# A change to a kernel

A Trainium2 kernel in raw Bass for eight cores. Each change is traced through the code before it is run; then its result is given, and at the end why.

## The inputs

From the reference program:

~~~python
D_MODEL = 1024
BATCH = 1
SEQ = 1024
DEPTH = 1
HEAD_DIM = 64
SWA_Q_HEADS = 8
SWA_KV_HEADS = 2
SWA_GROUP = SWA_Q_HEADS // SWA_KV_HEADS
WINDOW = 128
BLOCK = 128
FOX_HEADS = 8
ROPE_THETA = 10000.0
SWA_Q_W = SWA_Q_HEADS * HEAD_DIM
SWA_KV_W = SWA_KV_HEADS * HEAD_DIM
FOX_W = FOX_HEADS * HEAD_DIM
MIX_WIDTH = SWA_Q_W + FOX_W
IN_PROJ_W = SWA_Q_W + 2 * SWA_KV_W + 3 * FOX_W + FOX_HEADS
PEER_HEADS = 8
PEER_N_KEYS = 128
PEER_N_EXPERTS = PEER_N_KEYS ** 2
PEER_QUERY_DIM = 256
PEER_HALF = PEER_QUERY_DIM // 2
PEER_TOPK = 16
PEER_CHUNK = 128
PLE_DIM = 256
RMS_EPS = 1e-6
kernel_name = "hymba_swa_fox_peer_layer"
_drawn_inputs = setup_inputs
def setup_inputs(seed: int = 0) -> dict:
    key = jax.random.key(seed)
    ks = jax.random.split(key, 20)
    f32 = jnp.float32
    D = D_MODEL
    def nrm(k, shape, scale):
        return jax.random.normal(k, shape, f32) * scale
    def gain(k, shape):
        return 1.0 + 0.02 * jax.random.normal(k, shape, f32)
    return {
        "x": jax.random.normal(ks[0], (BATCH, SEQ, D), f32),
        "p": jax.random.normal(ks[1], (DEPTH, BATCH, SEQ, PLE_DIM), f32),
        "norm_mix_g": gain(ks[2], (DEPTH, D)),
        "w_in": nrm(ks[3], (DEPTH, D, IN_PROJ_W), D ** -0.5),
        "b_forget": jax.random.uniform(ks[4], (DEPTH, FOX_HEADS), f32, 1.0, 4.0),
        "sinks": nrm(ks[5], (DEPTH, SWA_Q_HEADS), 0.5),
        "g_out_a": gain(ks[6], (DEPTH, SWA_Q_W)),
        "g_out_b": gain(ks[7], (DEPTH, FOX_W)),
        "w_out": nrm(ks[8], (DEPTH, MIX_WIDTH, D), MIX_WIDTH ** -0.5),
        "norm_ffn_g": gain(ks[9], (DEPTH, D)),
        "w_query": nrm(ks[10], (DEPTH, D, PEER_HEADS * PEER_QUERY_DIM), D ** -0.5),
        "sub_keys": nrm(ks[11], (DEPTH, 2, PEER_N_KEYS, PEER_HALF), PEER_HALF ** -0.5),
        "expert_u": nrm(ks[12], (DEPTH, PEER_N_EXPERTS, D), D ** -0.5),
        "expert_v": nrm(ks[13], (DEPTH, PEER_N_EXPERTS, D), PEER_HEADS ** -0.5),
        "norm_ple_g": gain(ks[14], (DEPTH, D)),
        "w_ple_gate": nrm(ks[15], (DEPTH, D, D), D ** -0.5),
        "w_ple_proj": nrm(ks[16], (DEPTH, PLE_DIM, D), PLE_DIM ** -0.5),
        "norm_final_g": gain(ks[17], (D,)),
    }
def setup_inputs(seed=0):
    import zlib
    import numpy as np
    out = dict(_drawn_inputs(seed))
    spreads = {}
    factors = {'sinks': 7.428,
     'g_out_a': 10.719,
     'g_out_b': 11.135,
     'norm_ffn_g': 10.625,
     'norm_ple_g': 64.0,
     'norm_final_g': 8.299}
    for name, (base, spread) in spreads.items():
        noise = np.random.default_rng([zlib.crc32(name.encode()), seed]).standard_normal(out[name].shape)
        drawn = base * np.exp(spread * noise) if base else spread * noise
        out[name] = __import__('jax').numpy.asarray(drawn.astype(out[name].dtype))
    for name, factor in factors.items():
        out[name] = (out[name] * factor).astype(out[name].dtype)
    return out
~~~

## The kernel

This version passes the check below. Parts that the changes do not touch are left out, as marked.

~~~python
from contextlib import ExitStack
import numpy as np
import concourse.bass as bass
from concourse import mybir
F32 = mybir.dt.float32
F32R = mybir.dt.float32r
BF16 = mybir.dt.bfloat16
U32 = mybir.dt.uint32
ACT = mybir.ActivationFunctionType
ALU = mybir.AluOpType
AX = mybir.AxisListType
NCORES = 8
P = 128
# ... lines 14 to 16 left out
D = 1024
DC = D // P
HALF = 512
HEAD = 64
SWA_HEADS, SWA_KV, FOX_HEADS = 8, 2, 8
PAIRS = 4
# ... lines 23 to 29 left out
PEER_HEADS, KEYS, TOPK = 8, 128, 16
SEL = PEER_HEADS * TOPK
# ... lines 32 to 36 left out
def spread(ap, at, n):
    shape = list(ap.shape)
    return ap.unsqueeze(at).broadcast_to(shape[:at] + [n] + shape[at:])
def joined(ap):
    return ap.rearrange("p a b -> p (a b)")
class Tools:
    def __init__(self, nc):
        self.nc, self.held = nc, []
    def sem(self, name):
        self.held.append(self.nc.alloc_semaphore(name=name))
        return self.held[-1]
# ... lines 48 to 53 left out
    def sb(self, ctx, name, shape, dt=F32, side="left"):
        return ctx.enter_context(self.nc.sbuf_tensor(name, shape, dt, side=side))
    def ps(self, ctx, name, shape, dt=F32):
        return ctx.enter_context(self.nc.psum_tensor(name, shape, dt))
class Chain:
    def __init__(self, engine, sem):
        self.engine, self.sem, self.n = engine, sem, 0
# ... lines 61 to 64 left out
def three_passes(pe, out, lhs_hi, lhs_lo, rhs_hi, rhs_lo, first=True, last=True):
# ... lines 66 to 68 left out
class Pieces:
    VALUES, QUERIES, KEYS = range(0, DC), range(DC, 2 * DC), range(2 * DC, 2 * DC + PAIRS)
    N = KEYS.stop
    RAW, SLOTS = 5, 3
    def __init__(self, tl, first, ctx, d):
# ... lines 74 to 78 left out
        self.loaded = first.sems("piece_loaded", self.N - 1) + [tl.sem("piece_last_loaded")]
# ... lines 80 to 86 left out
        self.raw = tl.sb(self.raw_ctx, "piece_raw", [P, self.RAW, D], F32, "right")
# ... lines 88 to 109 left out
    def load(self, sp, p):
        if self.RAW <= p < self.N - 1:
            self.wait_split(sp, p - self.RAW)
        sp.dma_start(self.held(p), self.source(p)).then_inc(self.loaded[p], 16)
    def gain_keys(self, pool, p):
        pool.wait_ge(self.loaded[p], 16)
        rows = self.held(p).rearrange("p (k f) -> p k f", k=DC)
        pool.tensor_tensor(rows, rows, spread(self.gain[:], 2, P), ALU.mult).then_inc(self.gained, 1)
    def split_hi(self, act, p):
        act.wait_ge(self.loaded[p], 16)
        if p >= DC + self.SLOTS:
            act.wait_ge(self.used, p - DC - self.SLOTS + 1)
        if p in self.KEYS:
            act.wait_ge(self.gained, p - self.KEYS.start + 1)
            act.copy(self.parts(p)[0], self.held(p)).then_inc(self.hi_ready, 1)
        else:
            act.mul(self.parts(p)[0], self.held(p), self.row_gain(p)).then_inc(self.hi_ready, 1)
    def split_lo(self, engine, p):
        hi, lo = self.parts(p)
        engine.wait_ge(self.hi_ready, p + 1)
        if p in self.KEYS:
            q = engine.tensor_tensor(lo, self.held(p), hi.bitcast(F32), ALU.subtract)
        else:
            q = engine.scalar_tensor_tensor(out=lo, in0=self.held(p), scalar=self.row_gain(p), in1=hi.bitcast(F32),
                                            op0=ALU.mult, op1=ALU.subtract)
        q.then_inc(self.last_lo_ready if p == self.N - 1 else self.lo_ready, 1)
# ... lines 136 to 139 left out
def values_and_queries(nc, tl, d, const, banks, h, v, swa_k, queries, xt_hi, xt_lo, rstd, pieces):
# ... lines 141 to 147 left out
    with ExitStack() as ctx:
# ... lines 149 to 180 left out
        def _(sp):
# ... lines 182 to 208 left out
            sp.dma_start(const["ident"][:], d["ident"][:, :]).then_inc(ident_loaded, 16)
            sp.wait_ge(ident_loaded, 16)
        @block.scalar
        def _(act):
            def hi(i):
                act.wait_ge(xt_loaded[i], 16)
                act.copy(xt_hi[:, :, cols(i)], xt_in[:, i % XT]).then_inc(hi_ready, 1)
            def stats(i):
# ... lines 217 to 223 left out
                act.activation(root[:, t:t + 1], ssq[:, t:t + 1], ACT.Sqrt, scale=1.0 / D,
# ... lines 225 to 244 left out
            for p in range(EARLY.stop, pieces.KEYS.start + pieces.SLOTS):
                pieces.split_hi(act, p)
        @block.vector
        def _(dve):
            def lo(i):
                dve.wait_ge(hi_ready, i + 1)
                dve.tensor_tensor(xt_lo[:, :, cols(i)], xt_in[:, i % XT], xt_hi[:, :, cols(i)].bitcast(F32),
                                  ALU.subtract).then_inc(lo_ready, 1)
# ... lines 253 to 256 left out
            def keep(i):
# ... lines 258 to 261 left out
                if t >= PREV:
                    dve.tensor_scalar(v[:, t, 0:V_FOX], o[:, 0, 0:V_FOX], rstd[:, t:t + 1], None, ALU.mult)
                    dve.tensor_scalar(swa_k[:, t - PREV, :], o[:, 1, V_PART:V_PART + P], rstd[:, t:t + 1], None, ALU.mult)
                keep_fox_values(dve, v, rstd, t, joined(o)).then_inc(out_read, 1)
            def split(which):
                for p in which:
                    pieces.split_lo(dve, p)
# ... lines 269 to 285 left out
            split(range(EARLY.stop, pieces.KEYS.start))
            dve.wait_ge(pieces.used, DC)
            dve.tensor_scalar(queries[:], joined(out[Q_TURN % OUTS]), rstd[:, OWN:OWN + 1], None, ALU.mult) \
                .then_inc(out_read, 1)
            split(pieces.KEYS[:pieces.SLOTS])
            keep(NB - 2)
        @block.gpsimd
        def _(pool):
# ... lines 294 to 296 left out
            for p in pieces.KEYS[:pieces.SLOTS]:
                pieces.gain_keys(pool, p)
        @block.tensor
        def _(pe):
            def bank_free(turn):
                if turn >= OUTS:
                    pe.wait_ge(out_read, turn - OUTS + 1)
# ... lines 304 to 318 left out
            def own_queries():
                bank_free(Q_TURN)
                for k in range(DC):
                    pieces.wait_split(pe, DC + k)
                    w = pieces.parts(DC + k)
                    for n in range(2):
                        now = slice(n * HALF, (n + 1) * HALF)
                        q = three_passes(pe, out[Q_TURN % OUTS][:, n, :], xt_hi[:, k, cols(0)], xt_lo[:, k, cols(0)],
                                         w[0][:, now], w[1][:, now], k == 0, k == DC - 1)
# ... lines 328 to 338 left out
def keys_and_decay(nc, tl, ctx, d, const, banks, xt_hi, xt_lo, rstd, v, swa_k, queries, pieces, att, scratch):
# ... lines 340 to 352 left out
    z, z_neg, neg_abs, e, soft, low, log_f, after = (
        tl.sb(ctx, f"kd_{n}", [P, NB, FOX_HEADS])
        for n in ("z", "z_neg", "neg_abs", "e", "soft", "low", "log_f", "after"))
# ... lines 356 to 362 left out
    turned = banks["turned"][:].rearrange("p (a c) t -> p a c t", a=2)
# ... lines 364 to 383 left out
    turned_ready = tl.sem("kd_turned_ready")
# ... lines 385 to 392 left out
    def halves(u):
        return slice(u * HEAD, (u + 1) * HEAD)
    def heads_of(kind, part, u, half):
        if kind == SWA:
            return att["swa_q_" + part][halves(half), u * PAIRS:(u + 1) * PAIRS, :]
        return att["fox_q_" + part][halves(half), :, :].rearrange("p (c u) t -> p c u t", u=2)[:, :, u, :]
# ... lines 399 to 405 left out
    def keep_head_lo(dve, c, u):
        k = att["fox_k"][2 * c + u]
        dve.tensor_tensor(k[halves(1 - u), :], keys_f32[halves(u), :], k[halves(u), :].bitcast(F32),
                          ALU.subtract).then_inc(lo_read, 1)
    def keep_head_hi(act, c, u):
        act.copy(att["fox_k"][2 * c + u][halves(u), :], keys_f32[halves(u), :]).then_inc(hi_read, 1)
# ... lines 412 to 418 left out
    def sync(sp):
        pieces.load(sp, pieces.N - 1)
        for to, src in ((bias, d["b_forget"].partition_broadcast(P)), (later, d["later"][:, :]),
# ... lines 422 to 425 left out
            sp.dma_start(to[:], src).then_inc(small_loaded, 16)
        sp.wait_ge(filled, 3)
        sp.wait_ge(parts_ready, 1)
        for rows, n, part in ((att["key_rows"], 0, key_hi), (att["key_rows"], 1, key_lo),
                              (query_rows, 2, query_hi), (query_rows, 3, query_lo)):
            sp.dma_start(rows[n * FOX_HEADS:(n + 1) * FOX_HEADS, :].bitcast(F32), part[:].bitcast(F32)) \
                .then_inc(placed, 16)
        sp.wait_ge(placed, 64)
    def scalar(act):
# ... lines 435 to 446 left out
        act.copy(rstd_row[:, 0:HALF], turned[:, 0].rearrange("p c t -> p (c t)")).then_inc(row_ready, 1)
# ... lines 448 to 450 left out
        act.copy(token_sums[:], total[:, 0, 0:NB * FOX_HEADS]).then_inc(sums_kept, 1)
        act.wait_ge(turned_ready, 1)
        for kind in (FOX, SWA):
            for u in range(2):
                for to in range(2):
                    q = act.mul(heads_of(kind, "hi", u, to), turned[halves(u), kind, :, :], SCALE)
# ... lines 457 to 459 left out
    def gpsimd(pool):
        pool.wait_ge(rstd_split, 1)
        for part, of in ((rstd_diag_hi, rstd_hi), (rstd_diag_lo, rstd_lo)):
            pool.tensor_tensor(part[:], spread(const["ident"][:], 1, NB), spread(of[:].bitcast(F32), 2, P), ALU.mult) \
# ... lines 464 to 468 left out
        pieces.split_lo(pool, pieces.N - 1)
        pool.wait_ge(placed, 64)
        pool.wait_ge(small_loaded, 16 * N_SMALL)
        pool.tensor_tensor(att["fox_rows"][:], spread(query_rows[:].bitcast(F32), 1, FOX_HEADS),
                           spread(head_pick[:], 2, P), ALU.mult).then_inc(masked, 1)
    def vector(dve):
        chain = Chain(dve, step)
        def scale(c):
# ... lines 477 to 479 left out
            dve.tensor_tensor(keys_f32[:], joined(out[c % 2][:]), rstd_row[:], ALU.mult) \
                .then_inc(scaled_ready, 1)
        def rotate(x, heads, block_of, to):
            n = heads * HEAD
            view = x.rearrange("p (g s f) -> p g s f", g=heads, s=2)
            part = partner[:, to, 0:n].rearrange("p (g s f) -> p g s f", g=heads, s=2)
            for s in range(2):
                now = slice(s * HEAD // 2, (s + 1) * HEAD // 2)
                dve.tensor_tensor(part[:, :, s, :], view[:, :, 1 - s, :], spread(sin[:, block_of, now], 1, heads),
                                  ALU.mult)
            chain.step(dve.tensor_tensor(straight[:, to, 0:n].rearrange("p (g f) -> p g f", g=heads),
                                         x.rearrange("p (g f) -> p g f", g=heads),
                                         spread(cos[:, block_of, :], 1, heads), ALU.mult))
            dve.tensor_tensor(x, straight[:, to, 0:n], partner[:, to, 0:n], ALU.add).then_inc(rotated, 1)
        keep_fox_values(dve, v, rstd, VALUES_ORDER[-1], joined(banks["turned"][:]))
        chain.step(dve.tensor_copy(rstd_hi[:], rstd[:]))
        dve.tensor_tensor(rstd_lo[:], rstd[:], rstd_hi[:].bitcast(F32), ALU.subtract).then_inc(rstd_split, 1)
        dve.tensor_copy(att["ident16"][:], const["ident"][:])
        dve.wait_ge(small_loaded, 16 * N_SMALL)
        chain.step(dve.tensor_tensor(z[:], v[:, :, V_FORGET:V_KEEP], spread(bias[:], 1, NB), ALU.add))
        dve.tensor_scalar(low[:], z[:], 0.0, None, ALU.min)
        chain.step(dve.tensor_scalar(z_neg[:], z[:], -1.0, None, ALU.mult))
# ... lines 502 to 504 left out
        chain.step(dve.tensor_tensor(log_f[:], low[:], soft[:], ALU.subtract))
# ... lines 506 to 512 left out
        dve.tensor_copy(rstd_row[:, HALF:T], turned[:, 1].rearrange("p c t -> p (c t)")).then_inc(row_ready, 1)
# ... lines 514 to 519 left out
        dve.tensor_scalar(att["neg_sinks"][:], att["sinks"][:], -1.0, None, ALU.mult)
# ... lines 521 to 524 left out
        chain.step(dve.tensor_tensor(key_lo[:], sums[:], key_hi[:].bitcast(F32), ALU.subtract))
        own = slice(OWN * P, T)
        dve.tensor_scalar(query_hi[:], key_hi[:, own].bitcast(F32), -1.0, None, ALU.mult)
        dve.tensor_scalar(query_lo[:], key_lo[:, own].bitcast(F32), -1.0, None, ALU.mult).then_inc(parts_ready, 1)
        dve.wait_ge(turned_ready, 1)
        for kind in (FOX, SWA):
            dve.wait_ge(q_hi_ready, (FOX, SWA).index(kind) + 1)
            for u in range(2):
                for to in range(2):
                    q = dve.scalar_tensor_tensor(out=heads_of(kind, "lo", u, to), in0=turned[halves(u), kind, :, :],
                                                 scalar=SCALE, in1=heads_of(kind, "hi", u, u).bitcast(F32),
                                                 op0=ALU.mult, op1=ALU.subtract)
# ... lines 537 to 544 left out
        for g in range(2):
            q = dve.tensor_tensor(att["swa_k"][halves(1 - g), g, :], total[halves(g), 0, 0:2 * P],
                                  att["swa_k"][halves(g), g, :].bitcast(F32), ALU.subtract)
        q.then_inc(swa_k_ready, 1)
        scale(3)
    def tensor(pe):
        def keys(c):
            p = pieces.KEYS[c]
# ... lines 553 to 556 left out
            for n in range(2):
                now = slice(n * HALF, (n + 1) * HALF)
                for k in range(DC):
                    rows = slice(k * P, (k + 1) * P)
                    q = three_passes(pe, out[c % 2][:, n, :], w[0][:, rows], w[1][:, rows],
                                     xt_hi[:, k, now], xt_lo[:, k, now], k == 0, k == DC - 1)
# ... lines 563 to 566 left out
        for n in range(2):
            for part in (rstd_diag_hi, rstd_diag_lo):
                q = pe.matmul(turned[:, n].rearrange("p c t -> p (c t)"), ones[:],
                              part[:, n * NB // 2:(n + 1) * NB // 2].rearrange("p b t -> p (b t)"),
                              start=(part is rstd_diag_hi), stop=(part is rstd_diag_lo))
# ... lines 572 to 579 left out
        for c in range(2 * PAIRS):
            q = pe.transpose(turned[:, c // PAIRS, c % PAIRS, :], queries[:, c * P:(c + 1) * P], const["ident"][:])
        q.then_inc(turned_ready, 1)
        pe.wait_ge(sums_kept, 1)
        for t in range(NB):
            q = pe.transpose(total[0:FOX_HEADS, t // (NB // 2), t % (NB // 2) * P:(t % (NB // 2) + 1) * P],
                             token_sums[:, t * FOX_HEADS:(t + 1) * FOX_HEADS], const["ident"][:])
# ... lines 587 to 590 left out
        for b in range(2):
            q = pe.transpose(total[:, 0, b * P:(b + 1) * P], swa_k[:, b, :], const["ident"][:])
# ... lines 593 to 599 left out
def attention(nc, tl, ctx, const, v, att, ready, keep_last, keys_used, banks, mixed, h, w, loaded, norms, ahead):
# ... lines 601 to 613 left out
    turn = banks["turned"]
# ... lines 615 to 617 left out
    scored, max_ready, prob, turned, taken = (
        per_unit(n) for n in ("scored", "max_ready", "prob", "turned", "taken"))
# ... lines 620 to 625 left out
    masks, ident16, ident = att["masks"], att["ident16"], const["ident"]
# ... lines 627 to 630 left out
    act_t, halves = norms["act_t"], [slice(n * HALF, (n + 1) * HALF) for n in range(2)]
    product_of = (banks["wide"], banks["y"])
    OUT = 0
    def turned_at(i):
        return banks["small"][:, 0, i * P:(i + 1) * P] if i < len(EARLY) else turn[:, 2 * (i - len(EARLY)), :]
    def sync(sp):
        sp.wait_ge(*keys_used)
        for to, src, arrived in ahead:
            sp.dma_start(to, src).then_inc(arrived, 16)
        for u in (*FOX, SWA):
            sp.wait_ge(scored[u], PAIRS)
    def vector(dve):
# ... lines 643 to 659 left out
        def take_fox(u, c):
            dve.wait_ge(turned[u], c + 1)
            dve.tensor_copy(fox_turned[:, u, :, :], turn[:]).then_inc(taken[u], 1)
        def take(u, c):
# ... lines 664 to 672 left out
            dve.wait_ge(turned[u], c + 1)
            dve.tensor_copy(swa_turned[:], turn[:].rearrange("p (h b) q -> p h b q", b=4)[:, :, 0:2, :]) \
# ... lines 675 to 677 left out
        for c in range(PAIRS):
# ... lines 679 to 689 left out
            dve.tensor_tensor(mixed[:, fox_at:fox_at + 2 * HEAD].rearrange("p (h d) -> p h d", d=HEAD),
                              o[:, 0:2, :], spread(inv[:, 0:2], 2, HEAD), ALU.mult)
            swa = mixed[:, 0:SWA_HEADS * HEAD].rearrange("p (u c d) -> p u c d", u=2, d=HEAD)
            dve.tensor_tensor(swa[:, :, c, :], o[:, 2:4, :], spread(inv[:, 2:4], 2, HEAD),
                              ALU.mult).then_inc(o_read, 1)
        dve.wait_ge(loaded["row_gains"], 16)
        dve.wait_ge(mixed_turned, 2)
        for i, k in enumerate(LATE[2:]):
            q = dve.tensor_scalar(act_t[:, k, :], turned_at(len(EARLY) + 2 + i), w["row_gains"][:, OUT, k:k + 1], None,
                                  ALU.mult)
# ... lines 700 to 703 left out
        for n in range(2):
            for g in range(2):
                dve.wait_ge(norms["wide_ready"], 2 * n + g + 1)
                q = dve.scalar_tensor_tensor(out=h[:, halves[n]], in0=product_of[g][:, n, :],
                                             scalar=norms["rstd"][:, OUT, g:g + 1], in1=h[:, halves[n]],
                                             op0=ALU.mult, op1=ALU.add)
# ... lines 710 to 712 left out
            q.then_inc(norms["h_ready"], 1)
    def scalar(act):
        for c in range(PAIRS):
            for u in FOX:
                act.wait_ge(max_ready[u], c + 1)
                if c:
                    act.wait_ge(turned[u], c)
# ... lines 720 to 725 left out
            if c:
                act.wait_ge(turned[SWA], c)
# ... lines 728 to 735 left out
        act.wait_ge(loaded["row_gains"], 16)
        for part, chunks in enumerate((EARLY, LATE[:2])):
            act.wait_ge(mixed_turned, part + 1)
            for i, k in enumerate(chunks):
                q = act.mul(act_t[:, k, :], turned_at(len(EARLY) * part + i), w["row_gains"][:, OUT, k:k + 1])
            q.then_inc(act_t_ready[0], 1)
            if part == 0:
# ... lines 743 to 750 left out
    def tensor(pe):
        def score(u, c):
            if c:
                pe.wait_ge(prob[u], c)
            if u == SWA:
                for g in range(2):
                    for part in ("swa_q_hi", "swa_q_lo"):
                        pe.matmul(swa_s[:, g, :], att[part][:, g * PAIRS + c, :], att["swa_k"][:, g, :],
                                  start=(part == "swa_q_hi"), stop=False)
# ... lines 760 to 766 left out
            for n in range(2):
                now = slice(n * HALF, (n + 1) * HALF)
                out = fox_s[u][:, n, :]
                for part in ("fox_q_hi", "fox_q_lo"):
                    pe.matmul(out, att[part][:, head, :], att["fox_k"][head][:, now],
                              start=(part == "fox_q_hi"), stop=False)
# ... lines 773 to 775 left out
                q = pe.matmul(out, att["fox_rows"][:, head, :], att["key_rows"][:, now], start=False, stop=True)
            q.then_inc(scored[u], 1)
        def turn_probs(u, c):
# ... lines 779 to 783 left out
            if u == SWA:
                for g in range(2):
                    for b in range(2):
                        q = pe.transpose(turn[:, 4 * g + b, :], swa_p[:, g, b * P:(b + 1) * P], ident[:])
            else:
                for b in range(NB):
                    q = pe.transpose(turn[:, b, :], fox_p[:, u, b * P:(b + 1) * P], ident[:])
            q.then_inc(turned[u], 1)
# ... lines 792 to 806 left out
        def turn_mixed(part):
            pe.wait_ge(o_read, PAIRS - 1 + part)
            if part == 0:
                pe.wait_ge(prob[SWA], PAIRS)
            for i, k in enumerate((EARLY, LATE)[part]):
                q = pe.transpose(turned_at(len(EARLY) * part + i), mixed[:, k * P:(k + 1) * P], ident[:])
            q.then_inc(mixed_turned, 1)
        def turn_h():
            pe.wait_ge(norms["h_ready"], 1)
            for k in range(DC // 2):
                q = pe.transpose(turn[:, k, :], h[:, k * P:(k + 1) * P], ident[:])
            q.then_inc(norms["turned_ready"], 1)
        def project(k, n):
            g = k // (DC // 2)
            return pe.matmul(product_of[g][:, n, :], act_t[:, k, :], w["out"][:, k, halves[n]],
# ... lines 822 to 841 left out
        pe.wait_ge(loaded["out"], 16)
# ... lines 843 to 853 left out
        for n in range(2):
            for k in LATE:
                q = project(k, n)
                if k in (LATE[1], LATE[3]):
                    q.then_inc(norms["wide_ready"], 1)
                if (k, n) == (LATE[1], 1):
                    turn_h()
    return {"sync": sync, "vector": vector, "scalar": scalar, "tensor": tensor}
def rest(nc, tl, ctx, d, const, h, banks, norms, mixed, ple, w, loaded, stored, out_dram):
    U_RING = 8
    V_RING = PEER_HEADS
# ... lines 865 to 871 stand in the diff
    BY_TENSOR = [j for j in range(SEL) if j not in BY_VECTOR]
    WHOLE_BY_TENSOR = [j for j in WHOLE if j not in BY_VECTOR]
    ident, eps = const["ident"], const["eps"]
    square, ssq, mean, root, rstd, act_t = (norms[n] for n in ("square", "ssq", "mean", "root", "rstd", "act_t"))
    squared, rooted, rstd_ready, wide_ready, projected, h_ready, h_step = (
        norms[n] for n in ("squared", "rooted", "rstd_ready", "wide_ready", "projected", "h_ready", "h_step"))
    projected_first = norms["early"]
# ... lines 879 to 895 stand in the diff
    top_p = tl.sb(ctx, "top_p", [P, 2, TOPK], U32)
    left = tl.sb(ctx, "left", [P, 2, KEYS])
    pair_sum = tl.sb(ctx, "pair_sum", [P, TOPK, TOPK])
    pair_left = tl.sb(ctx, "pair_left", [P, TOPK * TOPK])
    neg_best = tl.sb(ctx, "neg_best", [P, PEER_HEADS])
    place = tl.sb(ctx, "place", [P, TOPK], U32)
# ... lines 902 to 906 left out
    gate_e = tl.sb(ctx, "gate_e", [P, PEER_HEADS, TOPK])
    gate_sum = tl.sb(ctx, "gate_sum", [P, PEER_HEADS])
    gate_inv = tl.sb(ctx, "gate_inv", [P, PEER_HEADS])
    gate = tl.sb(ctx, "gate", [P, SEL])
    u_rows = tl.sb(ctx, "u_rows", [P, U_RING, D])
    v_rows = w["query"][0][:].rearrange("p c k f -> p c (k f)")
    product = tl.sb(ctx, "product", [P, 2, D], BF16)
    gained = mixed
    dot = tl.sb(ctx, "dot", [P, SEL])
    gelu = tl.sb(ctx, "gelu", [P, SEL])
    coef = tl.sb(ctx, "coef", [P, SEL])
    q_out = [x[:, 0, 0:P] for x in (wide, y)]
# ... lines 919 to 924 stand in the diff
    ple_out = tl.sem("ple_out")
    ple_ready = tl.sem("ple_ready")
    mean_ready = tl.sem("mean_ready")
    scaled_ready = tl.sems("scaled_ready", 2)
    turned_ready = norms["turned_ready"]
    act_t_ready = tl.sems("act_t_ready", 2)
# ... lines 931 to 944 left out
    gelu_ready = tl.sem("gelu_ready")
    coef_ready = tl.sem("coef_ready")
    diag_ready = tl.sem("diag_ready")
    summed = tl.sem("summed")
    sig_ready = tl.sem("sig_ready")
    part_ready = tl.sem("part_ready")
# ... lines 951 to 960 stand in the diff
    SCORE_AFTER[2 * PEER_HEADS - 1] = (2 * PEER_HEADS - 2, 2 * PEER_HEADS - 1)
    def sync(sp):
        sp.dma_start(w["gate"][:], d["w_ple_gate"].rearrange("(k p) d -> p k d", p=P)).then_inc(loaded["ple_gate"], 16)
        def load_query(c):
            sp.dma_start(w["query"][1][:, c], d["w_query"][PEER_HEADS + c]).then_inc(loaded["query"][2 + c // 4], 16)
        for n, c in enumerate(projected_first):
            sp.wait_ge(projected, n + 1)
            load_query(c)
        sp.wait_ge(wide_ready, 4)
        sp.dma_start(iota[:], d["iota"].partition_broadcast(P)).then_inc(iota_loaded, 16)
        for c in range(PEER_HEADS):
# ... lines 972 to 977 left out
    def gpsimd(pool):
# ... lines 979 to 983 left out
        for j in range(SEL + GROUP):
# ... lines 985 to 990 left out
            if j == GROUP:
                pool.wait_ge(q_ready, PEER_HEADS)
# ... lines 993 to 997 left out
        pool.wait_ge(experts_ready, 2 * PEER_HEADS + 1)
# ... lines 999 to 1005 left out
        for n, cols in enumerate(GATE_COLS):
            pool.wait_ge(h_ready, 4 + n + 1)
            pool.tensor_tensor(gained[:, cols], h[:, cols], w["gain_final"][:, cols], ALU.mult).then_inc(gained_ready, 1)
    def scalar(act):
        done = [2]
        def squares(norm, n, src, cols):
            if done[0] >= 2:
                act.wait_ge(squared, done[0] - 1)
            act.activation(square[:, done[0] % 2, 0:cols.stop - cols.start], src[:, cols], ACT.Square,
                           accum_out=ssq[:, norm, n:n + 1]).then_inc(squared, 1)
            done[0] += 1
        def roots(norm):
            act.wait_ge(mean_ready, norm)
            act.activation(root[:, norm, 0:1], mean[:, norm:norm + 1], ACT.Sqrt, scale=1.0 / D,
                           bias=eps[:, 0:1]).then_inc(rooted, 1)
        def take_turned(i):
            act.wait_ge(turned_ready, 2 * (i - 1) + 1)
            for k in range(DC // 2):
                act.mul(act_t[:, k, :], turned[:, k, :], w["row_gains"][:, i, k:k + 1]).then_inc(act_t_ready[0], 1)
        for n in range(2):
            act.wait_ge(h_ready, n + 1)
# ... lines 1027 to 1030 left out
        for i in range(2 * PEER_HEADS):
# ... lines 1032 to 1034 left out
            act.copy(query[:, i % 2, :], q_out[i % 2]).then_inc(query_ready, 1)
            for j in SCORE_AFTER.get(i, ()):
                act.wait_ge(rstd_ready, FFN + 1)
                act.wait_ge(s_ready, j + 1)
                act.mul(scores[:, j // 2, j % 2, :], s_out[j % 2], rstd[:, FFN, 0:1]).then_inc(scores_ready, 1)
# ... lines 1040 to 1043 left out
        def activate(g):
            at = slice(g * GROUP, (g + 1) * GROUP)
            act.wait_ge(dotted, (g + 1) * GROUP)
            act.activation(gelu[:, at], dot[:, at], ACT.Gelu).then_inc(gelu_ready, 1)
        def diagonals(g):
            act.wait_ge(coef_ready, g + 1)
            for n, j in enumerate(BY_TENSOR):
                if j // GROUP == g:
# ... lines 1052 to 1060 stand in the diff
            activate(2 * i)
            diagonals(2 * i)
# ... lines 1063 to 1080 stand in the diff
        act.activation(const["warm"][:, 3:4], eps[:], ACT.Sigmoid)
        act.wait_ge(rstd_ready, PLE_NORM + 1)
        def sigmoid(n):
            act.wait_ge(wide_ready, 4 + n + 1)
            act.activation(xn[:, GATE_COLS[n]], gate_out[n], ACT.Sigmoid,
                           scale=rstd[:, PLE_NORM, 0:1]).then_inc(sig_ready, 1)
        sigmoid(0)
        for n in range(2):
            sigmoid(n + 1)
            act.wait_ge(h_ready, 4 + n + 1)
            squares(LAST, n, h, GATE_COLS[n])
# ... lines 1092 to 1095 left out
        act.mul(scaled[:, halves[1]], gained[:, halves[1]], rstd[:, LAST, 0:1]).then_inc(scaled_ready[1], 1)
    def vector(dve):
# ... lines 1098 to 1106 left out
        def experts(i, first, bits):
            now = slice(first, first + 8)
            n = 1 << bits
            dve.tensor_scalar(digit_u[:, 0, now], place[:, now], bits, None, ALU.logical_shift_right)
            chain.step(dve.tensor_scalar(digit_u[:, 1, now], place[:, now], n - 1, None, ALU.bitwise_and))
            chain.step(dve.tensor_tensor(pick[:, :, now, 0:n], spread(digit_u[:, :, now], 3, n),
                                         spread(spread(iota[:, 0:n], 1, 8), 1, 2), ALU.is_equal))
            chain.step(dve.tensor_tensor(pick[:, :, now, 0:n], pick[:, :, now, 0:n], spread(top_p[:, :, 0:n], 2, 8),
                                         ALU.mult))
            chain.step(dve.tensor_reduce(key[:, :, now], pick[:, :, now, 0:n], AX.X, ALU.add))
            dve.scalar_tensor_tensor(out=expert[:, i * TOPK + first:i * TOPK + first + 8], in0=key[:, 0, now],
                                     scalar=float(KEYS), in1=key[:, 1, now], op0=ALU.mult,
                                     op1=ALU.add).then_inc(experts_ready, 1)
        def choose(i):
            dve.wait_ge(scores_ready, 2 * i + 2)
            s = [scores[:, i, c, :] for c in range(2)]
# ... lines 1123 to 1128 left out
            chain.step(dve.tensor_tensor(few.rearrange("p (a b) -> p a b", a=8), spread(top_v[:, 0, 0:8], 2, 8),
                                         spread(top_v[:, 1, 0:8], 1, 8), ALU.add))
# ... lines 1131 to 1142 left out
            chain.step(dve.tensor_tensor(pair_sum[:], spread(top_v[:, 0, :], 2, TOPK),
                                         spread(top_v[:, 1, :], 1, TOPK), ALU.add))
# ... lines 1145 to 1148 left out
            dve.tensor_scalar(neg_best[:, i:i + 1], best[:, i, 0:1], -1.0, None, ALU.mult).then_inc(best_ready, 1)
        def half_experts():
            dve.wait_ge(experts_ready, 2 * PEER_HEADS)
            for n in range(2):
                q = dve.tensor_scalar(expert_half[:, n, :], expert[:, SEL - TOPK:SEL], 2.0, float(n), ALU.mult, ALU.add)
            q.then_inc(experts_ready, 1)
        def gates(i):
            dve.wait_ge(gate_e_ready, i + 1)
            dve.reciprocal(gate_inv[:, i:i + 1], gate_sum[:, i:i + 1]).then_inc(gate_inv_ready, 1)
            dve.wait_ge(gate_inv_ready, i + 1)
            dve.tensor_scalar(gate[:, i * TOPK:(i + 1) * TOPK], gate_e[:, i, :], gate_inv[:, i:i + 1], None,
                              ALU.mult).then_inc(gate_ready, 1)
        def coefs(g):
            at = slice(g * GROUP, (g + 1) * GROUP)
# ... lines 1163 to 1173 stand in the diff
                              spread(w["row_gains"][:, i, DC // 2:DC], 2, P), ALU.mult).then_inc(act_t_ready[1], 1)
        take_turned(1)
        whole_norm(FFN)
        dve.wait_ge(loaded["gains"], 32)
        dve.wait_ge(h_ready, 2)
        dve.scalar_tensor_tensor(out=xn[:], in0=h[:], scalar=rstd[:, FFN, 0:1], in1=w["gain_ffn"][:],
                                 op0=ALU.mult, op1=ALU.mult).then_inc(xn_ready, 1)
# ... lines 1181 to 1183 left out
        for i in range(PEER_HEADS):
            for k in range(TOPK):
# ... lines 1186 to 1191 left out
                dve.scalar_tensor_tensor(out=product[:, j % 2, :], in0=u_rows[:, j % U_RING, :], scalar=1.0,
                                         in1=xn[:], op0=ALU.mult, op1=ALU.mult,
                                         accum_out=dot[:, j:j + 1]).then_inc(dotted, 1)
                if k == GROUP - 1:
                    if i == 0:
                        choose(1)
                    gates(i)
            if i + 2 < PEER_HEADS:
# ... lines 1200 to 1214 stand in the diff
        def add_row(j, cols):
            return dve.scalar_tensor_tensor(out=h[:, cols], in0=v_rows[:, j % V_RING, cols], scalar=coef[:, j:j + 1],
                                            in1=h[:, cols], op0=ALU.mult, op1=ALU.add)
        def add_sum(n, steps):
            dve.wait_ge(summed, steps)
            return dve.tensor_tensor(h[:, halves[n]], h[:, halves[n]], y[:, n, :], ALU.add)
        for j in BY_VECTOR:
            dve.wait_ge(v_loaded[j % V_RING], 16 * (j // V_RING + 1))
            h_chain.step(add_row(j, slice(0, D) if j in WHOLE else halves[0]))
            if j in WHOLE:
                h_chain.step(add_sum(1, len(WHOLE_BY_TENSOR)))
        for n, j in enumerate(SPLIT):
            dve.wait_ge(v_half_loaded[n], 16)
            if j < SPLIT[-1]:
                h_chain.step(add_row(j, halves[1]))
            else:
# ... lines 1231 to 1239 stand in the diff
            dve.wait_ge(sig_ready, n + 1)
            dve.tensor_tensor(ple[:, cols], ple[:, cols], xn[:, cols], ALU.mult).then_inc(part_ready, 1)
            dve.wait_ge(part_ready, n + 1)
            dve.tensor_tensor(h[:, cols], h[:, cols], ple[:, cols], ALU.add).then_inc(h_ready, 1)
        dve.wait_ge(h_ready, 4 + len(GATE_COLS))
        dve.scalar_tensor_tensor(out=product[:, 0, cols], in0=h[:, cols], scalar=1.0, in1=h[:, cols], op0=ALU.mult,
                                 op1=ALU.mult, accum_out=ssq[:, LAST, 2:3]).then_inc(last_squared, 1)
        dve.wait_ge(last_squared, 1)
        whole_norm(LAST, len(GATE_COLS))
        dve.wait_ge(gained_ready, 2)
        dve.tensor_scalar(scaled[:, halves[0]], gained[:, halves[0]], rstd[:, LAST, 0:1], None, ALU.mult) \
            .then_inc(scaled_ready[0], 1)
    def tensor(pe):
        def turn(n, src):
            for k in range(n * DC // 2, (n + 1) * DC // 2):
                q = pe.transpose(turned[:, k, :], src[:, k * P:(k + 1) * P], ident[:])
            q.then_inc(turned_ready, 1)
        def query_product(i, ks):
            pe.wait_ge(loaded["query"][i // 4], 16 if i < PEER_HEADS else 64)
            for k in ks:
                q = pe.matmul(q_out[i % 2], w["query"][i // PEER_HEADS][:, i % PEER_HEADS, k, :], act_t[:, k, :],
                              start=(k == 0), stop=(k == DC - 1))
            if k == DC - 1:
                q.then_inc(q_ready, 1)
        first, second = range(DC // 2), range(DC // 2, DC)
        for k in first:
            pe.wait_ge(act_t_ready[0], k + 1)
            query_product(0, [k])
        pe.wait_ge(h_ready, 2)
        turn(1, h)
        query_product(1, first)
        pe.wait_ge(act_t_ready[1], 1)
        for i in range(2):
            query_product(i, second)
        pe.wait_ge(loaded["keys"], 16)
        for i in range(1, 2 * PEER_HEADS):
# ... lines 1276 to 1284 left out
        pe.wait_ge(loaded["ple"], 32)
# ... lines 1286 to 1288 left out
                              start=(k == 0), stop=(k == PLE // P - 1))
        q.then_inc(ple_out, 1)
        for i, j in enumerate(BY_TENSOR):
            pe.wait_ge(diag_ready, i + 1)
            pe.wait_ge(v_loaded[j % V_RING], 16 * (j // V_RING + 1))
            for n in range(2) if j in WHOLE else range(1):
# ... lines 1295 to 1328 stand in the diff
        @block.sync
        def _(sp):
            for phase in phases:
                if "sync" in phase:
                    phase["sync"](sp)
        @block.scalar
# ... lines 1335 to 1353 left out
def program(nc, d, out):
    with ExitStack() as top:
        tl = Tools(nc)
        whole = top.enter_context(ExitStack())
        const = {"ident": tl.sb(whole, "ident", [P, P]), "eps": tl.sb(whole, "eps", [P, 1]),
                 "warm": tl.sb(whole, "warm", [P, 5])}
        h = tl.sb(whole, "h", [P, D])
        loaded = {n: nc.alloc_semaphore(name=f"{n}_loaded")
                  for n in ("row_gains", "gains", "ple", "out", "keys", "ple_gate")}
        loaded["query"] = [nc.alloc_semaphore(name=f"query_loaded{n}") for n in range(4)]
        stored = nc.alloc_semaphore(name="stored")
        att_ctx = ExitStack()
        v = tl.sb(att_ctx, "v", [P, NB, V_KEEP])
        acts = ExitStack()
        xt_hi = tl.sb(acts, "xt_hi", [P, DC, T], F32R, "right")
        xt_lo = tl.sb(acts, "xt_lo", [P, DC, T], F32R, "right")
        swa_k = tl.sb(acts, "swa_k_tokens", [P, 2, P], F32, "right")
        queries = tl.sb(acts, "queries", [P, D], F32, "right")
        banks = {n: tl.ps(top, n, shape) for n, shape in (
            ("turned", [P, DC, P]), ("wide", [P, 2, HALF]), ("y", [P, 2, HALF]), ("small", [P, 2, HALF]))}
        first = Tools(nc)
        pieces = Pieces(tl, first, acts, d)
        rstd = tl.sb(att_ctx, "rstd_mix", [P, NB])
        values_and_queries(nc, first, d, const, banks, h, v, swa_k, queries, xt_hi, xt_lo, rstd, pieces)
        first.recycle()
# ... lines 1379 to 1381 left out
        scratch_ctx = ExitStack()
# ... lines 1383 to 1385 left out
        scratch_ctx.close()
        with ExitStack() as after_diag:
# ... lines 1388 to 1404 left out
        keys_ctx = ExitStack()
        keys, ready, keep_last = keys_and_decay(nc, tl, keys_ctx, d, const, banks, xt_hi, xt_lo, rstd, v, swa_k, queries,
                                                   pieces, att, scratch)
        keys_ctx.close()
        acts.close()
        late = top.enter_context(ExitStack())
        mixed = tl.sb(late, "mixed", [P, D], F32, "right")
        ple = tl.sb(late, "ple", [P, D], F32, "right")
        w = {n: tl.sb(late, n, [P, D], F32, "right") for n in ("gain_ffn", "gain_final")}
        w["row_gains"] = tl.sb(late, "row_gains", [P, 3, DC], F32, "right")
        w["ple_proj"] = tl.sb(late, "w_ple_proj", [P, PLE // P, D], F32, "right")
        w["p_t"] = tl.sb(late, "p_t", [P, PLE // P, P], F32, "right")
        w["keys"] = tl.sb(late, "sub_keys", [P, 2, KEYS], F32, "right")
        norms = {n: tl.sb(late, n, shape, dt, "right") for n, shape, dt in (
            ("act_t", [P, DC, P], F32), ("square", [P, 2, HALF], BF16), ("ssq", [P, 4, 3], F32), ("mean", [P, 4], F32),
            ("root", [P, 4, 2], F32), ("rstd", [P, 4, 2], F32))}
        query_a = tl.sb(late, "w_query", [P, PEER_HEADS, DC, P], F32, "right")
        early = ExitStack()
        query_b = tl.sb(early, "w_out_then_query", [P, PEER_HEADS, DC, P], F32, "right")
# ... lines 1424 to 1426 left out
        norms.update({n: tl.sem(n) for n in ("squared", "rooted", "rstd_ready", "wide_ready", "projected", "turned_ready",
                                             "h_ready", "h_step")})
        attend = attention(
            nc, tl, att_ctx, const, v, att, ready, keep_last, (pieces.used, DC + PAIRS), banks, mixed, h, w, loaded, norms,
            [(w["row_gains"][:], d["row_gains"][:, :, :], loaded["row_gains"]),
             (w["out"], d["w_out"].rearrange("(k p) d -> p k d", p=P), loaded["out"]),
             *((w[g][:], d[g].partition_broadcast(P), loaded["gains"]) for g in ("gain_ffn", "gain_final")),
             (w["keys"][:], d["sub_keys"].rearrange("c p k -> p c k"), loaded["keys"]),
             *((query_a[:, 4 * n:4 * n + 4], d["w_query"][4 * n:4 * n + 4].rearrange("c p k f -> p c k f"),
                loaded["query"][n]) for n in range(2)),
             (w["ple_proj"][:], d["w_ple_proj"].rearrange("(k p) d -> p k d", p=P), loaded["ple"]),
# ... lines 1438 to 1444 stand in the diff
        return np.ascontiguousarray(a)
    w_in = np.asarray(i["w_in"])[0]
    swa_k0 = SWA_HEADS * HEAD
    swa_v0 = swa_k0 + SWA_KV * HEAD
    fox_q0 = swa_v0 + SWA_KV * HEAD
    fox_k0 = fox_q0 + FOX_HEADS * HEAD
# ... lines 1451 to 1460 left out
    return {
        "norm_mix_g": contiguous(np.asarray(i["norm_mix_g"])[0].reshape(DC, P).T),
        "row_gains": contiguous(np.stack([np.concatenate([i["g_out_a"][0], i["g_out_b"][0]]), i["norm_ffn_g"][0],
# ... lines 1464 to 1467 left out
        "w_q": contiguous(w_in[:, q_cols].reshape(DC, P, D)),
# ... lines 1469 to 1479 left out
def constants():
    row = np.arange(ROWS)
    return {
        "ident": np.eye(P, dtype=np.float32),
# ... lines 1484 to 1494 left out
    before = np.where((k > q) & (core > 0), 0.0, NEG)
# ... lines 1496 to 1502 left out
def kernel(**inputs):
# ... lines 1504 to 1509 left out
    for core in range(NCORES):
        order = [(core + 1 + t) % NB for t in range(NB)]
        own = slice(core * P, (core + 1) * P)
        x = host["x"][0].reshape(NB, P, D)[order]
        maps.append({**shared, **core_constants(core),
                     "x": np.ascontiguousarray(x.reshape(T, D)),
# ... lines 1516 to 1519 left out
    out = nc.dram_tensor("out", (P, D), F32, kind="ExternalOutput").ap()
    program(nc, dram, out)
    r = _run(nc, [{f"in_{n}": a for n, a in m.items()} for m in maps], core_ids=list(range(NCORES)))
    return np.concatenate([r.results[c]["out"] for c in range(NCORES)], 0).reshape(1, T, D)
~~~

## The check

Each version is built for the chip and then run in the instruction-level simulator with its race detector on. The run must end, and the outputs must be finite and agree with the reference within bounds. A version can fail by a data race, a semaphore race, a deadlock, NaN or inf, wrong values, a read of memory that it has not written, or a refusal by the build. The simulator fills memory that was never written with NaN and refuses most reads of bytes that still belong to an earlier tile.

## Change 1, to the kernel above

~~~diff
--- before.py
+++ after.py
@@ -865,7 +865,6 @@
     GROUP = 8
     GROUPS = SEL // GROUP
     DIAGS = GROUP
-    GATE_SPLIT = {i: (2 * i - 2, 2 * i - 1) for i in range(1, 1 + DC // 2)}
     SPLIT = range(SEL - 7, SEL)
     WHOLE = range(SPLIT.start)
     BY_VECTOR = (SPLIT.start - 1, *SPLIT[1:4:2])
@@ -879,17 +878,10 @@
     turned, wide, y = (banks[n] for n in ("turned", "wide", "y"))
     scaled = tl.sb(ctx, "scaled", [P, D])
     xn = tl.sb(ctx, "xn", [P, D])
-    choosing = ExitStack()
-    scores = tl.sb(choosing, "scores", [P, PEER_HEADS, 2, KEYS])
-    choosing.close()
-    act_hi = tl.sb(ctx, "act_hi", [P, DC, P], F32R)
-    act_lo = tl.sb(ctx, "act_lo", [P, DC, P], F32R)
+    scores = tl.sb(ctx, "scores", [P, PEER_HEADS, 2, KEYS])
     diag = tl.sb(ctx, "diag", [P, DIAGS, P])
     best = tl.sb(ctx, "best", [P, PEER_HEADS, TOPK])
-    raw = ExitStack()
-    w["gate"] = tl.sb(raw, "w_gate", [P, DC, D])
-    raw.close()
-    w["gate_lo"] = tl.sb(ctx, "w_gate_lo", [P, DC, D], F32R)
+    w["gate"] = tl.sb(ctx, "w_gate", [P, DC, D])
     query = tl.sb(ctx, "query", [P, 2, P])
     iota = tl.sb(ctx, "iota", [P, TOPK])
     top_v = tl.sb(ctx, "top_v", [P, 2, TOPK])
@@ -919,6 +911,7 @@
     s_bank = [banks["small"][:, s, :] for s in range(2)]
     s_out = [b[:, 0:KEYS] for b in s_bank]
     STAY_WARM = 8
+    FIRST, SECOND_BY_SCALAR, SECOND_BY_VECTOR = range(DC // 2), range(DC // 2, DC // 2 + 2), range(DC // 2 + 2, DC)
     GATE_COLS = [slice(0, 3 * P), slice(3 * P, 6 * P), slice(6 * P, D)]
     gate_out = [wide[:, 0, 0:3 * P], wide[:, 1, 0:3 * P], s_bank[0][:, 0:2 * P]]
     iota_loaded = tl.sem("iota_loaded")
@@ -951,10 +944,8 @@
     xn_ready = tl.sem("xn_ready")
     last_squared = tl.sem("last_squared")
     gained_ready = tl.sem("gained_ready")
-    act_hi_ready = tl.sem("act_hi_ready")
-    act_lo_ready = tl.sem("act_lo_ready")
-    gate_hi_ready = tl.sem("gate_hi_ready")
-    gate_lo_ready = tl.sem("gate_lo_ready")
+    gate_act_by_scalar = tl.sem("gate_act_by_scalar")
+    gate_act_by_vector = tl.sem("gate_act_by_vector")
     OUT, FFN, PLE_NORM, LAST = range(4)
     halves = [slice(n * HALF, (n + 1) * HALF) for n in range(2)]
     SCORE_AFTER = {1: (0, 1), **{i: (i - 1,) for i in range(3, 2 * PEER_HEADS)}}
@@ -1052,9 +1043,6 @@
                     if n >= DIAGS:
                         act.wait_ge(summed, n - DIAGS + 1)
                     act.mul(diag[:, n % DIAGS, :], ident[:], coef[:, j:j + 1]).then_inc(diag_ready, 1)
-        def gate_weights_hi(k):
-            act.wait_ge(loaded["ple_gate"], 16)
-            act.mul(w["gate_hi"][:, k, :], w["gate"][:, k, :], w["row_gains"][:, 2, k:k + 1]).then_inc(gate_hi_ready, 1)
         gate_exp(0)
         gate_exp(1)
         for i in range(PEER_HEADS):
@@ -1063,18 +1051,15 @@
             if i == 0:
                 act.wait_ge(ple_out, 1)
                 act.copy(ple[:], joined(wide[:])).then_inc(ple_ready, 1)
-            if i in GATE_SPLIT:
-                for g in GATE_SPLIT[i]:
-                    gate_weights_hi(g)
             activate(2 * i + 1)
             if i + 2 < PEER_HEADS:
                 gate_exp(i + 2)
             diagonals(2 * i + 1)
         act.activation(const["warm"][:, 2:3], eps[:], ACT.Sqrt)
         for n in range(2):
-            now = slice(n * DC // 2, (n + 1) * DC // 2)
             act.wait_ge(turned_ready, 2 + n + 1)
-            act.copy(act_hi[:, now, :], turned[:, now, :]).then_inc(act_hi_ready, 1)
+            for k in (FIRST, SECOND_BY_SCALAR)[n]:
+                act.mul(act_t[:, k, :], turned[:, k, :], w["row_gains"][:, 2, k:k + 1]).then_inc(gate_act_by_scalar, 1)
             act.wait_ge(h_ready, 2 + n + 1)
             squares(PLE_NORM, n, h, halves[n])
         roots(PLE_NORM)
@@ -1163,11 +1148,6 @@
             dve.wait_ge(gelu_ready, g + 1)
             dve.wait_ge(gate_ready, g * GROUP // TOPK + 1)
             dve.tensor_tensor(coef[:, at], gelu[:, at], gate[:, at], ALU.mult).then_inc(coef_ready, 1)
-        def gate_weights_lo(k):
-            dve.wait_ge(gate_hi_ready, k + 1)
-            dve.scalar_tensor_tensor(out=w["gate_lo"][:, k, :], in0=w["gate"][:, k, :],
-                                     scalar=w["row_gains"][:, 2, k:k + 1], in1=w["gate_hi"][:, k, :].bitcast(F32),
-                                     op0=ALU.mult, op1=ALU.subtract).then_inc(gate_lo_ready, 1)
         def take_turned(i):
             dve.wait_ge(turned_ready, 2 * (i - 1) + 2)
             dve.tensor_tensor(act_t[:, DC // 2:DC, :], turned[:, DC // 2:DC, :],
@@ -1200,15 +1180,7 @@
                 choose(i + 2)
             if i + 2 == PEER_HEADS - 1:
                 half_experts()
-            if i in GATE_SPLIT:
-                for g in GATE_SPLIT[i]:
-                    gate_weights_lo(g)
         coefs(GROUPS - 1)
-        def split_lo(n):
-            now = slice(n * DC // 2, (n + 1) * DC // 2)
-            dve.wait_ge(act_hi_ready, n + 1)
-            dve.tensor_tensor(act_lo[:, now, :], turned[:, now, :], act_hi[:, now, :].bitcast(F32),
-                              ALU.subtract).then_inc(act_lo_ready, 1)
         dve.wait_ge(coef_ready, GROUPS)
         h_chain = Chain(dve, h_step)
         h_chain.n = 2
@@ -1231,9 +1203,10 @@
                 add_row(j, halves[1]).then_inc(h_ready, 1)
             if n == 0:
                 add_sum(0, len(BY_TENSOR)).then_inc(h_ready, 1)
-            if n == 2:
-                split_lo(0)
-        split_lo(1)
+        now = slice(SECOND_BY_VECTOR.start, SECOND_BY_VECTOR.stop)
+        dve.wait_ge(turned_ready, 4)
+        dve.tensor_tensor(act_t[:, now, :], turned[:, now, :], spread(w["row_gains"][:, 2, now], 2, P),
+                          ALU.mult).then_inc(gate_act_by_vector, 1)
         whole_norm(PLE_NORM)
         dve.wait_ge(ple_ready, 1)
         for n, cols in enumerate(GATE_COLS):
@@ -1295,34 +1268,27 @@
                 q = pe.matmul(y[:, n, :], diag[:, i % DIAGS, :], v_rows[:, j % V_RING, halves[n]], start=(i == 0),
                               stop=(j == (BY_TENSOR, WHOLE_BY_TENSOR)[n][-1]))
             q.then_inc(summed, 1)
-        pe.wait_ge(gate_lo_ready, DC)
+        pe.wait_ge(loaded["ple_gate"], 16)
         pe.wait_ge(ple_ready, 1)
-        def by_hi(n, ks):
-            for k in ks:
-                for part in ("gate_hi", "gate_lo"):
-                    pe.matmul(gate_out[n], act_hi[:, k, :], w[part][:, k, GATE_COLS[n]],
-                              start=(k == 0 and part == "gate_hi"), stop=False)
-        def by_lo(n, ks):
-            for k in ks:
-                q = pe.matmul(gate_out[n], act_lo[:, k, :], w["gate_hi"][:, k, GATE_COLS[n]],
-                              start=False, stop=(k == DC - 1))
-            return q
+        def gate_product(g, k):
+            return pe.matmul(gate_out[g], act_t[:, k, :], w["gate"][:, k, GATE_COLS[g]],
+                             start=(k == 0), stop=(k == DC - 1))
         pe.wait_ge(h_ready, 3)
         turn(0, h)
         for _ in range(STAY_WARM):
-            pe.matmul(gate_out[-1], w["gate_hi"][:, 0, 0:P], w["gate_hi"][:, 0, GATE_COLS[-1]], start=True, stop=True)
-        pe.wait_ge(act_hi_ready, 1)
-        for g in range(len(GATE_COLS)):
-            by_hi(g, first)
+            pe.matmul(gate_out[-1], w["gate"][:, 0, 0:P], w["gate"][:, 0, GATE_COLS[-1]], start=True, stop=True)
+        for k in FIRST:
+            pe.wait_ge(gate_act_by_scalar, k + 1)
+            for g in range(len(GATE_COLS)):
+                gate_product(g, k)
         pe.wait_ge(h_ready, 4)
         turn(1, h)
-        pe.wait_ge(act_lo_ready, 1)
+        pe.wait_ge(gate_act_by_scalar, len(FIRST) + len(SECOND_BY_SCALAR))
+        pe.wait_ge(gate_act_by_vector, 1)
         for g in range(len(GATE_COLS)):
-            by_lo(g, first)
-        pe.wait_ge(act_lo_ready, 2)
-        for g in range(len(GATE_COLS)):
-            by_hi(g, second)
-            by_lo(g, second).then_inc(wide_ready, 1)
+            for k in range(DC // 2, DC):
+                q = gate_product(g, k)
+            q.then_inc(wide_ready, 1)
     return {"sync": sync, "vector": vector, "scalar": scalar, "gpsimd": gpsimd, "tensor": tensor}
 def in_turn(nc, *phases):
     with nc.Block() as block:
@@ -1438,7 +1404,6 @@
              (w["p_t"][:], d["p_t"].rearrange("(k p) t -> p k t", p=P), loaded["ple"])])
         att_ctx.close()
         early.close()
-        w["gate_hi"] = tl.sb(late, "w_gate_hi", [P, DC, D], F32R, "right")
         in_turn(nc, keys, attend, rest(nc, tl, late, d, const, h, banks, norms, mixed, ple, w, loaded, stored, out))
 def layouts(i):
     def contiguous(a):
~~~

### Trace

**Step 1. The diff in order.**
- Hunk 1 removes `GATE_SPLIT`.
- Hunk 2 makes `scores` and `w["gate"]` ordinary tiles in `ctx` and removes `act_hi`, `act_lo` and `gate_lo`.
- Hunk 3 adds `FIRST` = 0..3, `SECOND_BY_SCALAR` = 4..5 and `SECOND_BY_VECTOR` = 6..7.
- Hunk 4 replaces four semaphores by `gate_act_by_scalar` and `gate_act_by_vector`.
- Hunks 5 and 6 remove the scalar weight split. Scalar now writes `act_t[:, k, :]` from `turned[:, k, :]` for k = 0..3, then 4..5.
- Hunks 7 to 9 remove the vector weight and activation splits. Vector now writes `act_t[:, 6:8, :]` from `turned[:, 6:8, :]`.
- Hunk 10 replaces the three-part gate product by one fp32 product per (g, k). The PE waits on `loaded["ple_gate"]` and the two new semaphores.
- Hunk 11 removes `gate_hi` on the right side.

**Step 2. Placement.** Does any left-side tile move? Before, `scores` (8·2·128·4 = 8192 B) was closed and `act_hi` plus `act_lo` (4096 B each) took its place, so `diag` began 8192 B further. Now `scores` itself holds those 8192 B. Before, `w["gate"]` (8·1024·4 = 32768 B) was closed and `gate_lo`, equally large, took its place. Now `gate` keeps it. `diag`, `best`, `query` and all later tiles keep their addresses. The right side loses 32768 B. No new overlap appears on the left stack, and nothing now takes the freed `w_out_then_query` bytes that `query_b` still uses. Space closes.

**Step 3. Who writes `w["gate"]` before its reads?** `sp.dma_start(w["gate"][:], ...).then_inc(loaded["ple_gate"], 16)` is the first sync instruction of this phase, at the same address as before. The PE has `pe.wait_ge(loaded["ple_gate"], 16)` ahead of the warm matmuls and every `gate_product`. One DMA gives exactly 16. No in-place rewrite of those bytes remains, since `gate_lo` is gone. This read is covered.

**Step 4. Reuse of `act_t`.** The FFN query products read `act_t`. Could the new scalar write of `act_t[:, 0, :]` overtake them? Scalar waits `turned_ready >= 2 + 0 + 1 = 3`. Counts: `turn_h` gives 1, `turn(1, h)` gives 2, the late `turn(0, h)` gives 3 and the late `turn(1, h)` gives 4. The third increment sits on a PE transpose issued after all query products, and the Trainium skill's TensorE page says matmuls complete in program order. The vector write waits for 4, which is later still. Both writes are ordered after the old reads.

**Step 5. PE waits on the new activations.** For k = 0, the PE waits `gate_act_by_scalar >= 1`, for k = 3 it waits for 4. Scalar increments once per k, in order: 4 after FIRST, 6 after k = 5. In the second half the PE waits for 4 + 2 = 6 and for `gate_act_by_vector >= 1`, which the single vector instruction gives. Each semaphore has one incrementing engine. Is there a cycle? Scalar's k = 4 needs `turned_ready` 4, which needs `h_ready` 4. That comes from vector's last `add_row`, before vector's new wait. Scalar also waits `h_ready` 3 before `squares`, and that comes from `add_sum(0, ...)`, earlier. No cycle shows.

**Step 6. PSUM accumulation.** `gate_out[0]` is `wide` bank 0, `gate_out[1]` is `wide` bank 1 and `gate_out[2]` is bank 0 of `small`. The widths are 384, 384 and 256 fp32. For k = 0 each g starts its own bank with `start=True`, and k = 1..7 accumulate. The groups are interleaved, but no two share a bank. The warm matmuls write `gate_out[-1]` before its k = 0 start, which overwrites them. `turn(1, h)` between the halves writes only `turned`. The old `ple` contents of `wide` are read before `ple_ready`, which the PE awaits. At g = 0, 1, 2 the k = 7 product increments `wide_ready` to 5, 6, 7, and `sigmoid` waits for 4 + n + 1 = 5, 6, 7. This is sound.

**Step 7. Operand legality and arithmetic.** `act_t` and `w["gate"]` are both F32. `spread(w["row_gains"][:, 2, 6:8], 2, P)` has shape [128, 2, 128], matching `turned[:, 6:8, :]` and `act_t[:, 6:8, :]`. The vector instruction has one PSUM tensor input. The gain scales row k·128+p of h transposed, and the unscaled gate weights are used, so the product equals that of scaled weights. Values would be right.

**Step 8. Banks of `turned` under the second half.** `turned` is [P, 8, 128] fp32, 4096 B, or two banks of 2048 B. Indices 0..3 are bank 0 and 4..7 are bank 1. Scalar, for n = 1: `act.wait_ge(turned_ready, 4)`, then `act.mul(act_t[:, 4, :], turned[:, 4, :], ...)` and k = 5, reading bytes 2048..3071. Vector: `dve.wait_ge(turned_ready, 4)`, then `tensor_tensor` over `turned[:, 6:8, :]`, reading bytes 3072..4095. All 128 partitions are used by both. Is there an order between them? Vector does not wait on `gate_act_by_scalar`, and scalar does not wait on `gate_act_by_vector`. The next links are scalar's `h_ready` 4, already given before, and `roots`, which waits on `mean_ready` after its own reads. Nothing orders the pair.

**Step 9. Does read beside read matter here?** The Trainium skill's PSUM page says that two engines on one bank and quadrant at once raise a collision, ScalarE read with VectorE read included, even on disjoint columns. The removed code ordered this pair: the vector subtraction waited on `act_hi_ready`. The FFN `take_turned` gives scalar 0..3 and vector 4..7, separate banks. In attention, `turned_at` places its late chunks at 0, 2 for scalar and 4, 6 for vector, again separate banks. The new split 4..5 against 6..7 is the one that stays within a bank.

**Step 10. Do they meet in time?** Both are released by the same increment, that of `turn(1, h)`. Vector has finished its last `add_row` before it and is idle. Scalar has only `squares` of the first half before it, which needed `h_ready` 3, so it is probably idle too. Two scalar muls of 128 columns and one vector pass of 256 columns would overlap by hundreds of nanoseconds.

**Step 11. Weighing.** Placement, `act_t` reuse, the semaphore counts, accumulation and arithmetic all close. The one fault is the unordered pair of reads of bank 1 of `turned` by scalar and vector after `turned_ready` reaches 4. The forecast is a PSUM bank conflict, reported as a race. The remaining doubt is whether the check reports a conflict between two reads.

Verdict before the run: it fails with a data race (chance of passing: 13 in 100).

### Result

The version failed with a data race.

~~~text
PsumBankConflict: PSUM bank conflict (core 0): Activation READ(turned) and the earlier DVE READ(turned) both use PSUM bank 1, partitions 0-31, and nothing orders them: the earlier instruction is DVE instruction #586 and engine Activation is only synchronized with DVE instructions through #585.
Prior Instruction I-2620 : DVE TensorTensor wait:S[turned_ready]>=4 out=[dt.float32@act_t_set+768:[[1024, 128], [1, 256]]] in=[dt.float32@turned_set+768:[[1024, 128], [1, 256]], dt.float32@row_gains_set+22:[[24, 128], [1, 2], [0, 128]]] op=AluOpType.mult  update:S[gate_act_by_vector]++1
Current Instruction I-1451 : ACT Activation wait:S[turned_ready]>=4 out=[dt.float32@act_t_set+512:[[1024, 128], [1, 128]]] in=[dt.float32@turned_set+512:[[1024, 128], [1, 128]], 0, dt.float32@row_gains_set+20:[[24, 128], [1, 1]], 0] func=ActivationFunctionType.Identity  update:S[gate_act_by_scalar]++1
~~~

## Trying a fix

Step 8 found it: DVE I-2620 reads `turned` from +768 (chunks 6, 7) and Activation I-1451 from +512 (chunk 4), both in bank 1 and both released by `turned_ready` 4. Vector must wait for scalar's sixth `gate_act_by_scalar`, which covers chunks 4 and 5.

~~~diff
--- before.py
+++ after.py
@@ -1206,4 +1206,5 @@
         now = slice(SECOND_BY_VECTOR.start, SECOND_BY_VECTOR.stop)
         dve.wait_ge(turned_ready, 4)
+        dve.wait_ge(gate_act_by_scalar, len(FIRST) + len(SECOND_BY_SCALAR))
         dve.tensor_tensor(act_t[:, now, :], turned[:, now, :], spread(w["row_gains"][:, 2, now], 2, P),
                           ALU.mult).then_inc(gate_act_by_vector, 1)
~~~

The wait puts both scalar reads of bank 1 before the vector read. Scalar reaches count 6 after `turned_ready` 4 and `h_ready` 3, both of which depend only on vector work ahead of the new wait; its `roots` wait on `mean_ready` comes later, so no cycle arises. No space changes. A second fault hidden in left-out lines is the remaining risk, and it seems small. Chance of passing: 92 in 100.

The patched version passed the check.

The run confirms that one wait closes the reported conflict without a deadlock; it was not made on a chip. The patch cures the fault and gives up the overlap of the two engines' reads. The forecast's "both of which depend only on vector work ahead of the new wait" is false: `turn(1, h)` also follows PE waits on `gate_act_by_scalar`, up to 4. Scalar gives those four counts after `turned_ready` 3, ahead of its k = 4, so still no cycle arises. Nor must vector be the one that waits: scalar could instead wait for `gate_act_by_vector` before k = 4, which was not run.

## Why change 1 failed

The rule is in the Trainium skill's PSUM page: two engines on one bank and quadrant need an order, reads against reads and disjoint columns included. Before the change, `dve.wait_ge(act_hi_ready, n + 1)` gave that order. On a chip the conflict would matter if the two reads overlapped: the page measured the collision error and mostly wrong data for overlapping ScalarE and VectorE reads. Overlap here is likely, but not run.

The trace in hindsight. The forecast before the first run was right. Step 8 decided it, and the message's offsets, times 4, give that step's byte starts. Step 9 supplied the rule and named the lost wait on `act_hi_ready`. Step 10's "probably idle" and its overlap time are estimates, not run. The result settles the doubt left in step 11, whether two reads are reported: they are. The patched version passed with that order restored by a wait on `gate_act_by_scalar`.

To carry over. When a change leaves two engines' accesses to one PSUM tile with no wait between them, convert each engine's slice to bytes, counted from the start of a bank, and divide by 2048. Two unordered accesses by different engines to one bank and quadrant conflict, even if both are reads and their columns are disjoint.
